# A change to a kernel

A Trainium2 kernel in raw Bass. Each change is traced through the code before it is run; then its result is given, and at the end why.

## The inputs

From the reference program:

~~~python
D_MODEL = 1024
BATCH = 1
SEQ = 512
DEPTH = 1
DEC_BATCH = 8
DEC_SEQ = 8
PAST_LEN = 2048
PAGE_SIZE = 128
SW_HEADS = 8
SW_KV_HEADS = 2
SW_GROUP = SW_HEADS // SW_KV_HEADS
SW_HEAD_DIM = 64
WINDOW = 128
SW_BLOCK = 128
HG_HEADS = 4
HG_KEY_DIM = 128
HG_VAL_DIM = 128
HG_CHUNK = 64
MEM_LEN = 256
MX_HEADS = 4
MX_HEAD_DIM = 128
SW_Q = SW_HEADS * SW_HEAD_DIM
SW_KV = SW_KV_HEADS * SW_HEAD_DIM
HG_K = HG_HEADS * HG_KEY_DIM
HG_V = HG_HEADS * HG_VAL_DIM
MX_W = MX_HEADS * MX_HEAD_DIM
N_BRANCH = 3
IN_SIZES = (SW_Q, SW_KV, SW_KV, HG_K, HG_K, HG_V, HG_V, MX_W, N_BRANCH * D_MODEL)
IN_WIDTH = sum(IN_SIZES)
IN_OFFSETS = tuple(int(o) for o in np.cumsum(IN_SIZES)[:-1])
D_FF = ((8 * D_MODEL + 3 * 256 - 1) // (3 * 256)) * 256
ALPHA = (2.0 * DEPTH) ** 0.25
BETA = (8.0 * DEPTH) ** -0.25
LN_EPS = 1e-5
RMS_EPS = 1e-6
kernel_name = 'hybrid_swa_sink_hgrn2_memory_decode_step'
~~~

The reference program's inputs, by name, type and shape:

~~~text
x_prompt: float32 [1, 512, 1024]
x_sample: float32 [8, 8, 1024]
cache_k_win: float32 [1, 8, 128, 2, 64]
cache_v_win: float32 [1, 8, 128, 2, 64]
state_hgrn: float32 [1, 8, 4, 128, 128]
cache_mem_k: float32 [1, 8, 256, 4, 128]
cache_mem_v: float32 [1, 8, 256, 4, 128]
mem_prompt: float32 [1, 256, 1024]
ln0_w: float32 [1024]
ln0_b: float32 [1024]
w_in: float32 [1, 1024, 6400]
w_up_sw: float32 [1, 512, 1024]
w_up_hg: float32 [1, 512, 1024]
w_up_mx: float32 [1, 512, 1024]
sw_sinks: float32 [1, 8]
hg_lower_bound: float32 [2, 512]
hg_norm_w: float32 [1, 128]
w_mem_kv: float32 [1, 1024, 1024]
w_o: float32 [1, 1024, 1024]
ln1_w: float32 [1, 1024]
ln1_b: float32 [1, 1024]
w_ffn_in: float32 [1, 1024, 5632]
w_ffn_out: float32 [1, 2816, 1024]
ln2_w: float32 [1, 1024]
ln2_b: float32 [1, 1024]
~~~

## The kernel

This version passes the check below. Parts that the changes do not touch are left out, as marked.

~~~python
from contextlib import ExitStack
import numpy as np
import concourse.bass as bass
from concourse import mybir
F32 = mybir.dt.float32
F32R = mybir.dt.float32r
BF16 = mybir.dt.bfloat16
ALU = mybir.AluOpType
ACT = mybir.ActivationFunctionType
AX = mybir.AxisListType
P = 128
D = 1024
KT = D // P
SEQ, NB, NS = 512, 8, 8
T = SEQ + NB * NS
TH = T // 2
WIN, MEM = 128, 256
NBLK = SEQ // P
FF = 2816
FT_ = FF // P
LN_EPS, RMS_EPS = 1e-5, 1e-6
ALPHA = 2.0 ** 0.25
LEVELS = [64, 32, 16, 8, 4, 2, 1]
SAMPLE_LEVELS = [4, 2, 1]
MASKED = -3.0e37
GATE_OF = (0, 2, 1)
TOKENS = [(P * t, P) for t in range(NBLK)] + [(SEQ, NB * NS)]
C_SK, C_SV, C_HQ, C_HF, C_HI, C_HG, C_MQ, C_GATE = 512, 640, 768, 1280, 1792, 2304, 2816, 3328
# ... lines 29 to 60 left out
def halves_order(tail):
    return [(c, half) for c in range(tail) for half in range(2)] + \
        [(c, 0) for c in range(tail, KT)] + [(c, 1) for c in range(KT - 1, tail - 1, -1)]
O_TAIL, Y_TAIL = 1, 5
Y_PAIRED = [*range(Y_TAIL), KT - 1]
Y_LATE = (2, 3, 4)
Y_EARLY_C = [c for c in range(KT) if c != Y_TAIL]
Y_TURNS = {(("y", KT - 2, 1), 8): (0, range(KT)), (("y", KT - 2, 1), 12): (1, range(KT)),
           (("y", Y_TAIL, 1), 8): (2, Y_EARLY_C), (("y", Y_TAIL, 1), 12): (3, Y_EARLY_C),
           (("y", Y_TAIL, 1), 16): (4, Y_EARLY_C)}
Y_SHARED = (0, 1, 2, 4)
HEAD_TILES = [(kind, h) for kind in ("mq", "hq", "hi") for h in range(4)] + \
    [("hg", 0), ("hg", 1)] + [("hf", h) for h in range(4)] + [("hg", 2), ("hg", 3)]
def ffn_order(j):
    if j == 0:
        return [("fg", 0, 0), ("fu", 0, 0), ("fg", 1, 0), ("fg", 0, 1), ("fu", 0, 1), ("fg", 1, 1)]
    return [("fu", 1, 0), ("fu", 1, 1)]
FIRST_PAIR = 2
PAIRS = FT_ - FIRST_PAIR
KH = KT // 2
PRODUCT_AT = {"P5": 0, "P1": 2, "P2": 4, "P3": 5, "P6": 6, "P7": 8, "P4": 10}
BESIDE_AT = [
# ... lines 83 to 89 left out
EARLY_HI = range(FIRST_PAIR, FIRST_PAIR + 6)
LATE_HI = [j for j in range(FT_) if j not in EARLY_HI]
def pair_steps():
    steps = []
# ... lines 94 to 108 left out
def weight_units():
    units, outs = [], {}
    def unit(name, k0, nk, c0, nc_):
        units.append((name, k0, nk, c0, nc_))
        return len(units) - 1
    def full(kind, idx, name, c0):
        u = unit(name, 0, KT, c0, P)
        for half in range(2):
            outs[kind, idx, half] = [(u, k, k) for k in range(KT)]
    order = []
    def plan(keys):
        order.extend(keys)
    for idx in range(8):
# ... lines 122 to 127 left out
    for kind, idx, c0 in proj:
# ... lines 129 to 141 left out
    last = None
    for c, half in halves_order(O_TAIL):
# ... lines 144 to 148 left out
        for kind, c0 in (("fg", j * P), ("fu", FF + j * P)):
            full(kind, j, "ffn_in", c0)
        plan(ffn_order(j))
    for c, half in halves_order(Y_TAIL):
# ... lines 153 to 156 left out
        parts = []
# ... lines 158 to 164 left out
UNITS, OUTS, ORDER = weight_units()
def schedule():
    steps = [("init",), ("memx", 0), ("x_load",), ("split_hi", 0), ("split_lo", 0), ("memx", 1)]
# ... lines 168 to 171 left out
    def out(key, late=None, extras=()):
# ... lines 173 to 193 left out
    def part(name, i):
        if 0 <= i < len(state["side"]) and state["side"][i] is not None:
            steps.append((name,) + state["side"][i])
# ... lines 197 to 231 left out
        for key in keys[1:]:
# ... lines 233 to 242 left out
    for idx in range(8):
# ... lines 244 to 291 left out
    def summed():
        while pending:
            steps.append(pending.pop(0))
    def mean(ln, tail, half, c):
        return ("mean", ln, half, c, c == 0, c == (tail if half else KT - 1))
    extras = {(KT - 3, 1): [("var", 1, 0)], (KT - 4, 1): [("norm", 1, 0)]}
    for c, half in halves_order(O_TAIL):
# ... lines 299 to 321 left out
    for key in ffn_order(1):
# ... lines 323 to 325 left out
    def taken(key):
        n0 = len(steps)
        out(key)
        got = steps[n0:]
        del steps[n0:]
        return got
    for key in [("y",) + x for x in halves_order(Y_TAIL)][:-2]:
        out(key)
    six, five = taken(("y", KT - 2, 1)), taken(("y", Y_TAIL, 1))
    steps += six[:2] + [("y_stats", 0, 0), ("y_stats", 0, 1)] + six[2:4] + [("y_stats", 1, 0), ("y_stats", 1, 1)]
    steps += [("y_norm", 0), six[-1]] + six[4:-1] + [("y_norm", 1)] + five[:-1]
    steps += [("y_stats", t, 0) for t in Y_LATE] + five[-1:]
    steps += [("y_last",)] + [("y_stats", t, 1) for t in Y_LATE] + [("y_norm", t) for t in Y_LATE]
    return steps, number, beside, beside_keys
SCHEDULE, OUT_NO, BESIDE, BESIDE_KEYS = schedule()
MAIN_BANKS = 3
NRAW, NHI = 4, 3
S0_, S1_, T0_, T1_, V_ = 3, 4, 5, 6, 7
MEAN_BANK = (V_, T1_)
SUM_NO = {}
for _s in SCHEDULE:
    if _s[0] == "mean" and not _s[-1] and _s[-2] is False:
        SUM_NO[_s[1], _s[2]] = max(SUM_NO.values(), default=0) + 1
PRODUCT_NO, SNAP_NO, HID_NO, HI_NO, LO_NO, HALF_NO, SILU_NO, COMBINE_NO = ({} for _ in range(8))
# ... lines 350 to 355 left out
Y_NO = {}
# ... lines 357 to 359 left out
def build_decoder_layer(nc, a, outs_):
    ctx = ExitStack()
    with ctx:
        place = {"at": 16512}
        def sb(name, shape, dt, offset=None):
            size = int(np.prod(shape[1:])) * mybir.dt.size(dt)
            if offset is None:
                offset = place["at"]
                place["at"] += -(-size // 32) * 32
            return nc.alloc_sbuf_tensor_at(name, list(shape), dt, offset=offset)
        def sem(name):
            return ctx.enter_context(nc.semaphore(name))
        XH = sb("x_hi", [P, KT, T], F32R)
        XL = sb("x_lo", [P, KT, T], F32R)
        raw0 = place["at"]
        RAW = [sb(f"w_raw{i}", [P, 8, P], F32) for i in range(NRAW)]
        WL = [sb(f"w_lo{i}", [P, 8, P], F32R, raw0 + 4096 * i) for i in range(NRAW)]
        WH = [sb(f"w_hi{i}", [P, 8, P], F32R) for i in range(NHI)]
        IDENT = sb("ident", [P, P], F32)
        ONES = sb("ones", [P, P], F32)
        VEC = sb("vectors", [P, 64], F32)
        SMALL = sb("small", [P, 9], F32)
        SINK = sb("sinks8", [P, 9], F32)
        LB = sb("lower_bound", [P, 8], F32)
        LBT = sb("lower_tmp", [P, 12], F32)
        EPS = sb("eps", [P, 2], F32)
        ST = sb("softmax_stats", [P, 2, 28], F32)
        BNS = sb("bn", [P, 5, 12], F32)
        BNV = sb("bn_mean_var", [P, 5, 2], F32)
        BNR = sb("bn_rstd", [P, 5], F32)
        EBL = sb("exp_b_last", [P, 4, NB], F32)
        EX = [sb(f"exp{i}", [P, TH], F32) for i in range(2)]
        VT = sb("values_to_turn", [P, 4, P], F32, place["at"] - 2 * TH * 4)
        sg0 = place["at"]
        SG = [sb(f"gate{i}", [P, TH], F32) for i in range(4)]
        FT = [sb(f"to_turn{i}", [P, T], F32, sg0 + 4 * T * i) for i in range(2)]
        arena = place["at"]
        MIX = sb("mix", [P, KT, T], F32)
        OSH = sb("branch_hi", [P, 4, T], F32R)
        OSL = sb("branch_lo", [P, 4, T], F32R)
        o = arena
        XP = sb("probs", [P, 2, 4, 2 * P], F32, o); o += 8192
        PT = sb("probs_T", [P, 4, 2, P], F32, o); o += 4096
        NEGD = sb("negd", [P, 2 * P], F32, o); o += 1024
        NEGS = sb("negs", [P, 4, WIN + NB * NS], F32, o); o += 3072
        PTM = sb("probs_T_masked", [P, 4, 2, P], F32, o - 4096)
        RING = [sb(f"mem_ring{i}", [P, 2, 512], F32, o + 4096 * i) for i in range(4)]; o += 16384
        QM = sb("q_masked", [P, NB, 4, 32], F32, o)
        MKTM = sb("mem_k_tokens", [P, 2, 512], F32, o)
        proj0 = place["at"]
        SQ = sb("sq", [P, 4, T], F32)
        MQ = sb("mq", [P, 4, T], F32)
        HQ = sb("hq", [P, 4, T], F32)
        HB = sb("hb", [P, 4, T], F32)
        HK = sb("hk", [P, 4, T], F32)
        HV = sb("hv", [P, NBLK + 1, 512], F32)
        HG = sb("hg", [P, 4, T], F32)
        skv = place["at"]
        SK = sb("sk", [P, T], F32)
        SV = sb("sv", [P, NBLK + 1, P], F32)
        mkv = place["at"]
        MKT = sb("mem_kT", [P, 4, MEM], F32)
        MV = sb("mem_v", [P, 2, 512], F32)
        hq0 = proj0 + 2 * 4 * T * 4
        MX = [sb(f"mem_x{i}", [P, D], F32, hq0 + 4096 * i) for i in range(2)]
        MH = sb("mem_hi", [P, KT, MEM], F32R, hq0 + 8192)
        ML = sb("mem_lo", [P, KT, MEM], F32R, hq0 + 16384)
        hv0 = hq0 + 3 * 4 * T * 4
        XS = [sb(f"x_tokens{i}", [P, D], F32, arena + 4096 * i if i < 3 else hv0 + 4096 * (i - 3))
              for i in range(5)]
        hg0 = hv0 + (NBLK + 1) * 512 * 4
        XT = [sb(f"x_normed{i}", [P, KT, P], F32, hg0 + 4096 * i) for i in range(2)]
        VR = sb("vector_rows", [64, P], F32, hg0 + 8192)
        E = [sb(f"decay{i}", [P, 8, P], F32, proj0 + 4096 * i) for i in range(2)]
        ASB = [sb(f"a_sum{i}", [P, P], F32, proj0 + 8192 + 512 * i) for i in range(2)]
        hs = place["at"]
        AM = sb("a_masked", [P, 8, P], F32)
        EK = sb("decay_k", [P, 8, P], F32)
        EQ = sb("decay_q", [P, 8, P], F32)
        QE = sb("exp_b", [P, P], F32)
        QW = [sb(f"q_exp_b{i}", [P, P], F32) for i in range(3)]
        KTM = [sb(f"k_tokens{i}", [P, P], F32) for i in range(2)]
        RRS = sb("rms_rstd", [P, 8, TH], F32, hs)
        RSQ = sb("rms_squares", [P, 4, TH], F32, hs + 8 * TH * 4)
        MASKS = sb("masks", [P, 8, P], F32)
        MASK_ROWS = MASKS[:].rearrange("p l t -> p (l t)")
        BLOCK_MASK = MASK_ROWS[:, 0:192].rearrange("p (l t) -> p l t", l=6)
        BLOCKS = MASK_ROWS[:, 192:320].rearrange("p (j t) -> p j t", j=4)
        SAMPLE_MASK = MASK_ROWS[:, 320:576].rearrange("p (l t) -> p l t", l=4)
        AM_ROWS = AM[:].rearrange("p l t -> p (l t)")
        AMB, AMC = AM_ROWS[:, 0:192].rearrange("p (l t) -> p l t", l=6), AM_ROWS[:, 192:224]
        RST = sb("reset", [P, T], BF16)
        STATE = sb("state", [P, 4, P], F32)
        KC = sb("win_k", [P, NB, P], F32, hs)
        VC = sb("win_v", [P, NB, P], F32, hs + 4096)
        KTS = sb("win_kT", [P, NB, P], F32, hs + 8192)
        MKB = [sb(f"mem_kT_batch{i}", [P, 4, MEM], F32, hs + 4096 * i) for i in range(2)]
        SKTM = sb("sk_tokens", [P, 2, P], F32, hs + 12288)
        QSB = sb("sample_q", [P, NB, 32], F32, hs + 13312)
        mq0 = proj0 + 4 * T * 4
        SIN = [sb(f"sample_state{i}", [P, NB, P], F32, o) for i, o in enumerate((mkv, mq0))]
        SOUT = [sb(f"sample_state_new{i}", [P, NB, P], F32, o + 4096) for i, o in enumerate((mkv, mq0))]
        VB = [sb(f"v_by_batch{i}", [64, 4, P], F32, o) for i, o in enumerate((skv, hv0))]
        assert place["at"] <= 229368, place["at"]
        MIXH = sb("mix_hi", [P, KT, T], F32R, proj0)
        MIXL = sb("mix_lo", [P, KT, T], F32R, proj0 + KT * T * 4)
# ... lines 466 to 469 left out
        Y = {1: sb("pre_norm", [P, KT, T], F32, y0), 2: sb("pre_norm2", [P, KT, T], F32, 16512 + KT * T * 4)}
        even0, odd0 = arena, proj0 + 2 * KT * T * 4
        SQR = sb("squares", [P, KT, TH], F32, squares0)
        W2ROW = sb("ln2_w_rows", [P, D], F32, odd0)
        B2ROW = sb("ln2_b_rows", [P, D], F32, odd0 + 4096)
        OUTT = [sb(f"out_tokens{i}", [P, D], F32, odd0 + 8192 + 4096 * i) for i in range(4)]
        TSH = sb("x_sum_hi", [P, 4, KH, TH], F32R, proj0)
        TS = sb("x_sum", [P, 4, KH, TH], F32, proj0 + KT * T * 4)
        TSL = sb("x_sum_lo", [P, 4, KH, TH], F32R, proj0 + KT * T * 4)
# ... lines 479 to 481 left out
        PH = [sb(f"pair_hi{i}", [P, 7, KH, P], F32R, o) for i, o in enumerate(pair0["hi"])]
        A0 = [sb(f"gate_weights{i}", [P, KT, P], F32, o) for i, o in enumerate(pair0["a0"])]
        A1 = [sb(f"up_weights{i}", [P, KT, P], F32, o) for i, o in enumerate(pair0["a1"])]
        SS = [sb(f"weight_sums{i}", [P, 3, KH, P], F32, o) for i, o in enumerate(pair0["ss"])]
        A0L = [sb(f"gate_weights_lo{i}", [P, KT, P], F32R, o) for i, o in enumerate(pair0["a0"])]
        A1L = [sb(f"up_weights_lo{i}", [P, KT, P], F32R, o) for i, o in enumerate(pair0["a1"])]
        SSL = [sb(f"weight_sums_lo{i}", [P, 3, KH, P], F32R, o) for i, o in enumerate(pair0["ss"])]
# ... lines 489 to 495 left out
        HID = [sb(f"hidden{j}", [P, T], F32, o) for j, o in enumerate(hid_at)]
        GL = [sb(f"hidden_lo{j}", [P, T], F32R, o) for j, o in enumerate(hid_at)]
# ... lines 498 to 500 left out
        GH = [sb(f"hidden_hi{j}", [P, T], F32R, hi_at[j]) for j in range(FT_)]
        BANK = [ctx.enter_context(nc.psum_tensor(f"bank{i}", [P, 512], F32)) for i in range(8)]
        raw_in = [sem(f"raw_in{i}") for i in range(NRAW)]
        w_hi, w_lo, w_lo_pool, w_used, out_ready = sem("w_hi"), sem("w_lo"), sem("w_lo_pool"), sem("w_used"), sem("out_ready")
        bank_free = [sem(f"bank_free{i}") for i in range(8)]
# ... lines 506 to 526 left out
        vb_ready, state_decayed, kv_stored = (sem(n) for n in ("vb_ready", "state_decayed", "kv_stored"))
        state_in, state_out = ([sem(f"{n}{i}") for i in range(2)] for n in ("state_in", "state_out"))
        rms_sq, rms_sum, rms_rstd, branch_split = (
            sem(n) for n in ("rms_sq", "rms_sum", "rms_rstd", "branch_split"))
        mix_split, y_ready, mean_ready, centered, squared, var_ready, ln_rstd = (
            sem(n) for n in ("mix_split", "y_ready", "mean_ready", "centered", "squared", "var_ready", "ln_rstd"))
        ln_scaled, ln_hi = sem("ln_scaled"), sem("ln_hi")
        y_turned = [sem(f"y_turned{i}") for i in range(2)]
        rows_in, x_whole, y_var, y_std, y_shift = (sem(n) for n in ("rows_in", "x_whole", "y_var", "y_std", "y_shift"))
        z_first, z_second, z_scaled, z_shared = (sem(n) for n in ("z_first", "z_second", "z_scaled", "z_shared"))
        hidden_ready, hidden_hi, hidden_split = (sem(n) for n in ("hidden_ready", "hidden_hi", "hidden_split"))
        bias_step, x_sum, x_sum_hi, x_sum_lo = (sem(n) for n in ("bias_step", "x_sum", "x_sum_hi", "x_sum_lo"))
        gate_in, up_in = ([sem(f"{n}{i}") for i in range(k)] for n, k in (("gate_in", 2), ("up_in", 3)))
# ... lines 540 to 548 left out
        NORMW = VEC[:, 56:57]
# ... lines 550 to 553 left out
        def values_at(u, r):
            return VT[:, r, :] if u[0] == "ws" else XP[:, att_no[u] % 2, 1, 0:P]
        TURNED_NO = {("ws",): 1, ("ms", 0): 2, ("ms", 1): 3}
        hg_units = [s[1:] for s in SCHEDULE if s[0] == "A" and s[1] == "h"]
        hg_no = {u: i for i, u in enumerate(hg_units)}
        first_use, last_use = {}, {}
        for key in ORDER:
# ... lines 561 to 564 left out
        inner_no = {u: i + 1 for i, u in enumerate(inner_uses)}
        def unit_used(eng, u):
            if u in inner_no:
                eng.wait_ge(w_used, inner_no[u])
            else:
                eng.wait_ge(out_ready, OUT_NO[last_use[u][0]] + 1)
        def main_bank(key):
            return OUT_NO[key] % MAIN_BANKS
        bank_use = {}
        def out_saved(eng, key):
            bank, count = bank_use[("out",) + key]
            eng.wait_ge(bank_free[bank], count)
        def raw_of(u):
            return RAW[u % NRAW] if u < UNIT2 else RAW2[(u - UNIT2) % NRAW]
        def lo_of_unit(u):
            return WL[u % NRAW] if u < UNIT2 else WL2[(u - UNIT2) % NRAW]
        def hi_of_unit(u):
            return WH[u % NHI] if u < UNIT2 else WH2[(u - UNIT2) % NHI]
        def product_done(eng, name, q):
            eng.wait_ge(product, PRODUCT_NO[name, q])
        def saved(eng, *what):
            bank, count = bank_use[what]
            eng.wait_ge(bank_free[bank], count)
        b7 = OUT_NO["y", KT - 1, 1] % MAIN_BANKS
        y_banks = {0: (3, 4), 1: (5, 6), 2: (3, 4), 3: (5, 6), 4: (7, b7)}
        def moving(key, k):
            kind, _, half = key
            cols = slice(half * TH, half * TH + TH)
            if kind == "mem":
                return MH[:, k, :], ML[:, k, :]
            if kind[:2] == "up":
                return OSH[:, k, cols], OSL[:, k, cols]
            if kind == "o":
                return MIXH[:, k, cols], MIXL[:, k, cols]
            if kind == "y":
                return GH[k][:, cols], GL[k][:, cols]
            return XH[:, k, cols], XL[:, k, cols]
        def bcast(ap, n):
            return ap.unsqueeze(2).to_broadcast([ap.shape[0], ap.shape[1], n])
        def over(ap, n):
            return ap.unsqueeze(1).to_broadcast([ap.shape[0], n, ap.shape[1]])
        def f32(ap):
            return ap.bitcast(F32)
# ... lines 608 to 628 left out
        def unit_tiles(u):
            return UNITS[u][2] * UNITS[u][4] // P
        EARLY_UNITS = range(4, 10)
        POOL_UNITS = [*EARLY_UNITS]
        VECTOR_UNITS = [u for u in range(len(UNITS)) if u not in POOL_UNITS]
        def split_lo(eng, u):
            eng.wait_ge(w_hi, u + 1)
            n = unit_tiles(u)
            eng.tensor_tensor(lo_of_unit(u)[:, 0:n, :], raw_of(u)[:, 0:n, :], f32(hi_of_unit(u)[:, 0:n, :]),
                              ALU.subtract).then_inc(w_lo_pool if u in POOL_UNITS else w_lo, 1)
        def lo_split(eng, u):
            if u in POOL_UNITS:
                eng.wait_ge(w_lo_pool, POOL_UNITS.index(u) + 1)
            else:
                eng.wait_ge(w_lo, VECTOR_UNITS.index(u) + 1)
        def hg_cols(n):
            return (P * n, P, LEVELS) if n < NBLK else (SEQ, NB * NS, SAMPLE_LEVELS)
        def lo_of(u):
            return P if u[:2] == ("w", 0) else 0
        def keys_free(eng, b):
            eng.wait_ge(memK_turned, b + 1)
            if b >= 2:
                last = b - 2
                if last % 4 < 3:
                    eng.wait_ge(mkb_used, 3 * (last // 4) + last % 4 + 1)
                else:
                    eng.wait_ge(scores_ready, att_no["ms", last // 4] + 1)
        SILU = ("hq", "hg", "fg")
        gate_used_no = {key: i + 1 for i, key in enumerate(k for k in ORDER if k[0][:2] == "up")}
        def sig_dst(key):
            kind, idx, half = key
            cols = slice(half * TH, half * TH + TH)
            if kind in ("hq", "hg", "hf"):
                return {"hq": HQ, "hg": HG, "hf": HB}[kind][:, idx, cols]
            return SG[2 * (idx % 2) + half][:]
        def level_view(ap, m):
            return ap.rearrange("p (b m) -> p b m", m=2 * m)
        block = ctx.enter_context(nc.Block())
        @block.tensor
        def _(pe):
            uses = [0] * 8
            def take(bank, *what):
                if uses[bank]:
                    pe.wait_ge(bank_free[bank], uses[bank])
                uses[bank] += 1
                if what:
                    bank_use[what] = (bank, uses[bank])
                return BANK[bank]
            def main(key):
                kind, idx, half = key
                if kind == "y" and idx in Y_PAIRED:
                    if half == 0:
                        main_pair(idx)
                    return
                bank = take(main_bank(key), "out", *key)
                if kind == "mem":
                    saved(pe, "memx", 1, 0)
                    saved(pe, "memx", 1, 1)
                elif kind[:2] != "up" and kind not in ("o", "fg", "fu", "y"):
                    pe.wait_ge(x_lo_done, 5 if half else 3)
                parts = OUTS[key]
                n = MEM if kind == "mem" else TH
                for i, (u, tile, k) in enumerate(parts):
                    if (key, i) in Y_TURNS:
                        turn_y(*Y_TURNS[key, i])
                    if first_use[u] == (key, i):
                        pe.wait_ge(w_hi, u + 1)
                        lo_split(pe, u)
                    if kind == "fg" and idx == 0:
                        pe.wait_ge(ln_lo[half], k + 1)
# ... lines 699 to 707 left out
                    if last_use[u] == (key, i) and u in inner_no:
                        mm.then_inc(w_used, 1)
                    if i == len(parts) - 1:
                        mm.then_inc(out_ready, 1)
                    if key in BESIDE_KEYS:
                        sample_keys(*BESIDE_KEYS[key], i)
                    if key in BESIDE:
                        if BESIDE[key][0] == "ms":
                            sample_values(BESIDE[key], KT * half + i)
                        else:
                            sample_state_out(BESIDE[key], i, len(parts))
            y_parts = [[0, 0] for _ in TOKENS]
            def turn_y(t, tiles):
                t0, n = TOKENS[t]
                for c in tiles:
                    j = c // 4
                    for half in range(2):
                        if t0 < TH * half + TH and t0 + n > TH * half:
                            pe.wait_ge(y_ready, Y_NO[2, half, c])
                    bank = BANK[y_banks[t][j]] if y_parts[t][j] else take(y_banks[t][j], "yT", t, j)
                    mm = pe.transpose(bank[0:n, P * (c % 4):P * (c % 4) + P], Y[2][:, c, t0:t0 + n], IDENT[:])
                    y_parts[t][j] += 1
                    if y_parts[t][j] == 4:
                        mm.then_inc(y_turned[j], 1)
            def main_pair(c):
                keys = ("y", c, 0), ("y", c, 1)
                banks = [take(main_bank(key), "out", *key) for key in keys]
                parts = OUTS[keys[0]]
                for unit in dict.fromkeys(u for u, _, _ in parts):
                    pe.wait_ge(w_hi, unit + 1)
                    lo_split(pe, unit)
                    for half in range(2):
                        bank = banks[half]
                        for i, (u, tile, k) in enumerate(parts):
                            if u != unit:
                                continue
                            if c == 0 and half == 0:
                                pe.wait_ge(hidden_split, HALF_NO[(k,)])
                            hi, lo = moving(keys[half], k)
                            wh, wl = hi_of_unit(u)[:, tile, :], lo_of_unit(u)[:, tile, :]
                            pe.matmul(bank[:, 0:TH], wh, lo, start=(i == 0), stop=False)
                            pe.matmul(bank[:, 0:TH], wl, hi, start=False, stop=False)
                            mm = pe.matmul(bank[:, 0:TH], wh, hi, start=False, stop=(i == len(parts) - 1))
                            if last_use[u] == (keys[half], i) and u in inner_no:
                                mm.then_inc(w_used, 1)
                        if unit == parts[-1][0]:
                            mm.then_inc(out_ready, 1)
            def pair_product(name, q):
                odd = 3 * (q % 2)
# ... lines 757 to 797 left out
            def ring_tile():
                i = n_ring[0]
                pe.wait_ge(ring_in[i % 4], 16 * (i // 4 + 1))
                n_ring[0] += 1
                return RING[i % 4]
            def turn_keys(b):
                keys = ring_tile()
                for s in range(2):
                    bank = take(T0_ + s, "memK", b, s)
                    for hh in range(2):
                        for c in range(2):
                            h = 2 * s + hh
                            mm = pe.transpose(bank[:, 256 * hh + P * c:256 * hh + P * c + P],
                                              keys[:, c, P * h:P * h + P], IDENT[:])
                mm.then_inc(memK_turned, 1)
# ... lines 813 to 825 left out
            def sample_keys(u, part, i):
                b = 4 * u[1] + 2 * part
                if i == 0:
                    if part:
                        sample_scores(u, 1)
                    turn_keys(b)
                elif i == 5:
                    sample_scores(u, 2 * part)
                    turn_keys(b + 1)
# ... lines 835 to 933 left out
            def turn_values(u):
                no = att_no[u]
                saved(pe, "pvt", no)
                bank = take(T0_, "pv", no)
                for r in range(4 if u[0] == "ws" else 1):
                    mm = pe.transpose(bank[:, P * r:P * r + P], values_at(u, r), IDENT[:])
                mm.then_inc(values_turned, 1)
# ... lines 941 to 1004 left out
            for s in SCHEDULE:
# ... lines 1006 to 1070 left out
                elif what == "rms_sum":
                    h = rest[0]
                    for half in range(2):
                        pe.wait_ge(rms_sq, 2 * h + half + 1)
                        bank = take((V_, T1_)[half], "rms", h, half)
                        pe.matmul(bank[:, 0:TH], ONES[:], RSQ[:, 2 * (h % 2) + half, :], start=True,
                                  stop=True).then_inc(rms_sum, 1)
                elif what == "mean" and rest[-1]:
                    ln, half, c, _, _ = rest
                    bank = take(MEAN_BANK[half], "mean", ln, half)
                    pe.wait_ge(tiles_summed, SUM_NO[ln, half])
                    pe.matmul(bank[:, 0:TH], ONES[:], EX[half][:], start=True, stop=False)
                    pe.wait_ge(y_ready, Y_NO[ln, half, c])
                    pe.matmul(bank[:, 0:TH], ONES[:], Y[ln][:, c, half * TH:half * TH + TH], start=False,
                              stop=True)\
# ... lines 1086 to 1088 left out
                    bank = take(T0_, "var", ln, half)
                    for c in range(KT):
                        pe.wait_ge(squared, 16 * (ln - 1) + 8 * half + c + 1)
                        mm = pe.matmul(bank[:, 0:TH], ONES[:], SQR[:, c, :], start=(c == 0), stop=(c == KT - 1))
                    mm.then_inc(var_ready, 1)
                elif what == "y_last":
                    for t in Y_LATE:
                        turn_y(t, [Y_TAIL])
        @block.sync
        def _(sp):
            sp.dma_start(IDENT[:], a["c_ident"]).then_inc(ident_in, 16)
            for i in range(2):
                sp.dma_start(MX[i][:], a["mem_prompt"][P * i:P * i + P, :]).then_inc(memx_in[i], 16)
            for u in range(UNIT2):
                if u >= NRAW:
                    unit_used(sp, u - NRAW)
                for dst, src in unit_source(u):
                    sp.dma_start(dst, src).then_inc(raw_in[u % NRAW], 16)
            w_ffn = a["w_ffn_in"].rearrange("(k p) n -> p k n", p=P)
            sp.wait_ge(mix_split, 2 * KT)
            for q in range(PAIRS):
                c0 = (FIRST_PAIR + q) * P
                if q >= 3:
                    product_done(sp, "P4", q - 3)
                sp.dma_start(A1[q % 3][:], w_ffn[:, :, FF + c0:FF + c0 + P]).then_inc(up_in[q % 3], 16)
                if q >= 2:
                    product_done(sp, "P2", q - 2)
                sp.dma_start(A0[q % 2][:], w_ffn[:, :, c0:c0 + P]).then_inc(gate_in[q % 2], 16)
            for u in range(UNIT2, len(UNITS)):
                if u >= UNIT2 + NRAW:
                    unit_used(sp, u - NRAW)
                elif u == UNIT2:
                    product_done(sp, "P2", PAIRS - 2)
                else:
                    product_done(sp, "P4", PAIRS - 2)
                for dst, src in unit_source(u):
                    sp.dma_start(dst, src).then_inc(raw_in[u % NRAW], 16)
            for t, (t0, n) in enumerate(TOKENS):
                dst = outs_["y_p"][t0:t0 + n, :] if t0 < SEQ else outs_["y_s"]
                sp.wait_ge(z_first, t + 1)
                sp.dma_start(dst[:, 0:512], OUTT[t % 4][0:n, 0:512]).then_inc(out_dma[t % 4], 16)
                if t in Y_SHARED:
                    sp.wait_ge(z_shared, Y_SHARED.index(t) + 1)
                else:
                    sp.wait_ge(z_second, [i for i in range(len(TOKENS)) if i not in Y_SHARED].index(t) + 1)
                sp.dma_start(dst[:, 512:D], OUTT[t % 4][0:n, 512:D]).then_inc(out_dma[t % 4], 16)
            for i, s in enumerate(out_dma):
                sp.wait_ge(s, 64 if i == 0 else 32)
        @block.gpsimd
        def _(pool):
            def load(sem_, dst, src):
                pool.dma_start(dst, src).then_inc(sem_, 16)
# ... lines 1141 to 1153 left out
            def load_ring(i):
                if 4 <= i < 12:
                    pool.wait_ge(memK_turned, i - 3)
                elif 12 <= i < 15:
                    pool.wait_ge(ring_used, i - 11)
                elif i == 15:
                    pool.wait_ge(pv_ready, att_no["ms", 0] + 1)
                src = a["mem_k_s"] if i < 8 else a["mem_v_s"]
                load(ring_in[i % 4], RING[i % 4][:], src[i % 8].rearrange("(c p) n -> p c n", p=P))
# ... lines 1163 to 1212 left out
            def load_states(h):
                load(state_in[h % 2], SIN[h % 2][:], a["state_in"][:, h].rearrange("b d e -> d b e"))
# ... lines 1215 to 1217 left out
            for s in SCHEDULE:
# ... lines 1219 to 1251 left out
                elif s[0] == "mean" and not s[4] and not s[5]:
                    _, ln, half, c, _, _ = s
                    pool.wait_ge(y_ready, Y_NO[ln, half, c])
                    second = last_sum[half] == 0
                    if not second:
# ... lines 1257 to 1284 left out
        def _(act):
# ... lines 1286 to 1288 left out
            def wait_gate_free(key):
                kind, idx, half = key
                if kind == "fg":
                    return
                if idx >= 2:
                    act.wait_ge(gate_used, gate_used_no["up" + kind[4], idx - 2, half])
                elif kind != "gate0":
                    act.wait_ge(gate_used, gate_used_no["up" + str(int(kind[4]) - 1), KT - 2 + idx, half])
            def step(ins):
                steps[0] += 1
                ins.then_inc(act_step, 1)
                act.wait_ge(act_step, steps[0])
            def copy(dst, src):
                return act.activation(dst, src, ACT.Copy)
            def main(key):
# ... lines 1304 to 1308 left out
                if kind == "mem":
                    act.wait_ge(out_ready, no + 1)
                    dst = MKT[:, idx, :] if idx < 4 else FT[idx % 2][:, 0:MEM]
                    copy(dst, BANK[b][:, 0:MEM]).then_inc(bank_free[b], 1)
                elif kind in ("sq", "mq", "sk", "sv", "hi"):
                    act.wait_ge(out_ready, no + 1)
                    dst = {"sq": SQ, "mq": MQ}[kind][:, idx, cols] if kind in ("sq", "mq") else \
                        (SK[:, cols] if kind == "sk" else FT[idx % 2][:, cols])
                    copy(dst, bank).then_inc(bank_free[b], 1)
                elif kind == "hf":
                    act.wait_ge(out_ready, no + 1)
                    if ex_use[half]:
                        act.wait_ge(ex_free[half], ex_use[half])
                    ex_use[half] += 1
                    act.activation(EX[half][:], bank, ACT.Exp, scale=-1.0).then_inc(bank_free[b], 1)
                elif kind in SILU or kind[:4] == "gate":
                    act.wait_ge(out_ready, no + 1)
                    if kind == "fg" and idx == 0:
                        act.wait_ge(ln_lo[half], KT)
# ... lines 1328 to 1331 left out
            def save_sample_keys(batches):
                for b in batches:
                    keys_free(act, b)
                    copy(MKB[b % 2][:, 0:2, :].rearrange("p h t -> p (h t)"), BANK[T0_][:, :])\
                        .then_inc(bank_free[T0_], 1)
# ... lines 1337 to 1355 left out
            def save_probs_T(u):
# ... lines 1357 to 1371 left out
                else:
                    c0 = lo_of(u) // P
                    for i in range(2):
                        src = BANK[T0_ + i][:, :].rearrange("p (a c t) -> p a c t", a=2, c=2)
                        copy(PT[:, 2 * i:2 * i + 2, c0:2, :], src[:, :, c0:2, :]).then_inc(bank_free[T0_ + i], 1)
            def save_values(u):
                kind, no = u[0], att_no[u]
# ... lines 1379 to 1392 left out
            def save_turned_values(u):
                act.wait_ge(values_turned, TURNED_NO[u])
                bank = BANK[T0_]
                if u[0] == "ws":
                    for kv in range(2):
                        rows = slice(64 * kv, 64 * kv + 64)
                        src = bank[rows, :].rearrange("p (b c j i) -> p c b j i", b=NB, c=2, j=4)[:, kv]
                        ins = copy(SQ[rows, :, SEQ:T].rearrange("p j (b i) -> p b j i", b=NB), src)
                else:
                    c0 = SEQ + 32 * u[1]
                    ins = copy(MQ[:, :, c0:c0 + 32], bank[:, 0:P].rearrange("p (h t) -> p h t", h=4))
                ins.then_inc(bank_free[T0_], 1)
# ... lines 1405 to 1426 left out
            def save_decayed_keys(u):
                no = hg_no[u]
                w = hg_cols(u[1])[1]
                act.wait_ge(kT_ready, no + 1)
                copy(KTM[no % 2][0:w, :], BANK[T0_][0:w, 0:P]).then_inc(bank_free[T0_], 1)
            def split(u):
                act.wait_ge(raw_in[u % NRAW], raw_full[u])
                if UNIT2 <= u < UNIT2 + NHI:
                    product_done(act, "P6" if u == UNIT2 else "P4", PAIRS - 2)
                elif u >= NHI:
                    unit_used(act, u - NHI)
                n = unit_tiles(u)
                copy(hi_of_unit(u)[:, 0:n, :], raw_of(u)[:, 0:n, :]).then_inc(w_hi, 1)
            def pair_split(group, q):
                ph = PH[q % 2]
# ... lines 1442 to 1654 left out
        def _(dve):
# ... lines 1656 to 1658 left out
            def step(ins):
                steps[0] += 1
                ins.then_inc(dve_step, 1)
                dve.wait_ge(dve_step, steps[0])
            def main(key):
# ... lines 1664 to 1686 left out
                elif kind[:2] == "up":
                    dve.wait_ge(out_ready, OUT_NO[key] + 1)
                    gate = SG[2 * (idx % 2) + half][:]
                    out_saved(dve, ("gate" + kind[2], idx, half))
# ... lines 1691 to 1695 left out
                    if kind == "up0":
                        dve.engine_nop().then_inc(gate_used, 1)
                    else:
                        dve.tensor_tensor(mix, mix, gate, ALU.add).then_inc(gate_used, 1)
                elif kind == "fu":
                    dve.wait_ge(out_ready, OUT_NO[key] + 1)
                    gate = SG[2 * (idx % 2) + half][:]
                    out_saved(dve, ("fg", idx, half))
                    dve.scalar_tensor_tensor(out=HID[idx][:, cols], in0=gate, scalar=0.5, in1=bank, op0=ALU.mult,
                                             op1=ALU.mult).then_inc(bank_free[b], 1)
                elif kind == "y":
                    y = Y[2][:, idx, cols]
                    dve.tensor_tensor(y, f32(XL[:, idx, cols]), f32(XH[:, idx, cols]), ALU.add).then_inc(x_whole, 1)
                    dve.wait_ge(out_ready, OUT_NO[key] + 1)
                    dve.wait_ge(x_whole, Y_NO[2, half, idx] - 2 * KT)
                    dve.scalar_tensor_tensor(out=y, in0=y, scalar=ALPHA, in1=bank, op0=ALU.mult, op1=ALU.add)\
                        .then_inc(bank_free[b], 1)
                    out_saved(dve, key)
                    dve.engine_nop().then_inc(y_ready, 1)
                elif kind == "o":
                    dve.wait_ge(out_ready, OUT_NO[key] + 1)
                    if key == ("o", 0, 0):
                        dve.wait_ge(prompt_state_out, 16)
# ... lines 1719 to 1722 left out
                    dve.scalar_tensor_tensor(out=y, in0=f32(XH[:, idx, cols]), scalar=ALPHA, in1=y,
                                             op0=ALU.mult, op1=ALU.add).then_inc(y_ready, 1)
            def x_sums(i):
                x = [[Y[1][:, KH * kk:KH * kk + KH, half * TH:half * TH + TH] for half in range(2)] for kk in range(2)]
# ... lines 1727 to 1772 left out
            def pair_low(group, q):
# ... lines 1774 to 1783 left out
                else:
                    out, x, hi = A1L[q % 3][:, :, :], A1[q % 3][:, :, :], ph[:, 2:4].rearrange("p s k n -> p (s k) n")
                dve.tensor_tensor(out, x, f32(hi), ALU.subtract).then_inc(pair_lo, 1)
            def pair_sum(name, q):
                odd = 3 * (q % 2)
                cols = slice(TH, T)
                if name == "C11":
# ... lines 1791 to 1794 left out
                    saved(dve, "C11", q)
                    dve.engine_nop().then_inc(summed_c11, 1)
                elif name == "C12":
                    product_done(dve, "P3", q)
# ... lines 1799 to 1801 left out
                    saved(dve, "C12", q)
                    dve.engine_nop().then_inc(summed_c12, 1)
                else:
                    product_done(dve, "P7", q)
# ... lines 1806 to 1808 left out
            def norm_lo(half, c):
                cols = slice(half * TH, half * TH + TH)
                dve.wait_ge(ln_hi, KT * half + c + 1)
                dve.scalar_tensor_tensor(out=XL[:, c, cols], in0=Y[1][:, c, cols], scalar=vec["ln1_b"][:, c:c + 1],
                                         in1=f32(XH[:, c, cols]), op0=ALU.add, op1=ALU.subtract)\
                    .then_inc(ln_lo[half], 1)
            def save_sample_keys(batches):
                for b in batches:
                    keys_free(dve, b)
                    dve.tensor_copy(MKB[b % 2][:, 2:4, :].rearrange("p h t -> p (h t)"), BANK[T1_][:, :])\
                        .then_inc(bank_free[T1_], 1)
# ... lines 1820 to 1856 left out
            def softmax_divide(u):
# ... lines 1858 to 1872 left out
                x = XP[:, no % 2, 0:ns, lo:w]
                dve.tensor_tensor(x, x, bcast(st[:, 24:24 + ns], w - lo), ALU.mult).then_inc(p_ready, 1)
            window_units = [u for u in att_units if u[0][0] == "w"]
            n_window_exps = {u: i + 1 for i, u in enumerate(window_units)}
# ... lines 1877 to 1944 left out
            for s in SCHEDULE:
# ... lines 1946 to 2024 left out
                elif what == "pair_hidden":
# ... lines 2026 to 2032 left out
                    else:
# ... lines 2034 to 2037 left out
                        dve.wait_ge(bank_free[bank], count)
                        dve.engine_nop().then_inc(hidden_ready, 1)
                elif what == "hidden_lo":
                    j = rest[0]
# ... lines 2042 to 2058 left out
                elif what == "rms_squares":
                    h = rest[0]
                    if h == 0:
                        for hh in range(4):
                            saved(dve, "ho", hg_no["h", NBLK, hh])
                        dve.wait_ge(kT_ready, len(hg_units))
                    if h >= 2:
                        dve.wait_ge(rms_sum, 2 * h - 2)
# ... lines 2067 to 2078 left out
                elif what == "branch":
                    br, j = rest
                    if j == 0:
                        if br == 0:
                            saved(dve, "pv", n_att - 1)
                        else:
                            dve.wait_ge(out_ready, OUT_NO[f"up{br - 1}", KT - 1, 1] + 1)
                    src = (SQ, MQ, HQ)[br][:, j, :]
                    step(dve.tensor_copy(OSH[:, j, :], src))
# ... lines 2088 to 2117 left out
                            .then_inc(ln_scaled, 1)
                        if ln == 1 and c >= 2:
                            norm_lo(half, c - 2)
                    if ln == 1:
                        norm_lo(half, KT - 2)
                        norm_lo(half, KT - 1)
                elif what == "y_stats":
                    t, j = rest
                    n = TOKENS[t][1]
                    dve.wait_ge(y_turned[j], t + 1)
                    ins = dve.bn_stats(BNS[0:n, t, 6 * j:6 * j + 6], BANK[y_banks[t][j]][0:n, :])
                    if j:
                        step(ins)
                        dve.bn_aggr(BNV[0:n, t, :], BNS[0:n, t, :]).then_inc(y_var, 1)
                elif what == "y_norm":
                    t = rest[0]
                    n = TOKENS[t][1]
# ... lines 2135 to 2152 left out
def kernel(x_prompt, x_sample, cache_k_win, cache_v_win, state_hgrn, cache_mem_k, cache_mem_v, mem_prompt,
# ... lines 2154 to 2185 left out
    for name, value in data.items():
        value = np.ascontiguousarray(value)
        arrays[f"in_{name}"] = value
        ins[name] = nc.dram_tensor(f"in_{name}", value.shape, mybir.dt.from_np(value.dtype),
                                   kind="ExternalInput").ap()
    for name, shape in shapes.items():
        outs[name] = nc.dram_tensor(f"out_{name}", shape, F32, kind="ExternalOutput").ap()
# ... lines 2193 to 2202 left out
~~~

## The check

Each version is built for the chip and then run in the instruction-level simulator with its race detector on. The run must end, and the outputs must be finite and agree with the reference within bounds. A version can fail by a data race, a semaphore race, a deadlock, NaN or inf, wrong values, a read of memory that it has not written, or a refusal by the build. The simulator fills memory that was never written with NaN and refuses most reads of bytes that still belong to an earlier tile.

## Change 1, to the kernel above

~~~diff
--- before.py
+++ after.py
@@ -64,6 +64,7 @@
 O_TAIL, Y_TAIL = 1, 5
 Y_PAIRED = [*range(Y_TAIL), KT - 1]
 Y_LATE = (2, 3, 4)
+Y_CUT = 3 * P - TH
 Y_EARLY_C = [c for c in range(KT) if c != Y_TAIL]
 Y_TURNS = {(("y", KT - 2, 1), 8): (0, range(KT)), (("y", KT - 2, 1), 12): (1, range(KT)),
            (("y", Y_TAIL, 1), 8): (2, Y_EARLY_C), (("y", Y_TAIL, 1), 12): (3, Y_EARLY_C),
@@ -334,8 +335,9 @@
     six, five = taken(("y", KT - 2, 1)), taken(("y", Y_TAIL, 1))
     steps += six[:2] + [("y_stats", 0, 0), ("y_stats", 0, 1)] + six[2:4] + [("y_stats", 1, 0), ("y_stats", 1, 1)]
     steps += [("y_norm", 0), six[-1]] + six[4:-1] + [("y_norm", 1)] + five[:-1]
-    steps += [("y_stats", t, 0) for t in Y_LATE] + five[-1:]
-    steps += [("y_last",)] + [("y_stats", t, 1) for t in Y_LATE] + [("y_norm", t) for t in Y_LATE]
+    steps += [("y_stats", 2, 0)] + five[-1:] + [("y_stats", 2, 1), ("y_norm", 2)]
+    steps += [("y_stats", t, 0) for t in (3, 4)] + [("y_rest",), ("y_last",)]
+    steps += [("y_stats", t, 1) for t in (3, 4)] + [("y_norm", t) for t in (3, 4)]
     return steps, number, beside, beside_keys
 SCHEDULE, OUT_NO, BESIDE, BESIDE_KEYS = schedule()
 MAIN_BANKS = 3
@@ -530,6 +532,7 @@
             sem(n) for n in ("rms_sq", "rms_sum", "rms_rstd", "branch_split"))
         mix_split, y_ready, mean_ready, centered, squared, var_ready, ln_rstd = (
             sem(n) for n in ("mix_split", "y_ready", "mean_ready", "centered", "squared", "var_ready", "ln_rstd"))
+        first_part, y_first = sem("first_part"), sem("y_first")
         ln_scaled, ln_hi = sem("ln_scaled"), sem("ln_hi")
         y_turned = [sem(f"y_turned{i}") for i in range(2)]
         rows_in, x_whole, y_var, y_std, y_shift = (sem(n) for n in ("rows_in", "x_whole", "y_var", "y_std", "y_shift"))
@@ -687,6 +690,9 @@
                 elif kind[:2] != "up" and kind not in ("o", "fg", "fu", "y"):
                     pe.wait_ge(x_lo_done, 5 if half else 3)
                 parts = OUTS[key]
+                if key == ("y", Y_TAIL, 1):
+                    main_last(key, bank, parts)
+                    return
                 n = MEM if kind == "mem" else TH
                 for i, (u, tile, k) in enumerate(parts):
                     if (key, i) in Y_TURNS:
@@ -722,6 +728,8 @@
                 for c in tiles:
                     j = c // 4
                     for half in range(2):
+                        if t == 2 and half and c == Y_TAIL:
+                            continue
                         if t0 < TH * half + TH and t0 + n > TH * half:
                             pe.wait_ge(y_ready, Y_NO[2, half, c])
                     bank = BANK[y_banks[t][j]] if y_parts[t][j] else take(y_banks[t][j], "yT", t, j)
@@ -729,6 +737,28 @@
                     y_parts[t][j] += 1
                     if y_parts[t][j] == 4:
                         mm.then_inc(y_turned[j], 1)
+            def main_last(key, bank, parts):
+                for sub, (c0, c1) in enumerate(((0, Y_CUT), (Y_CUT, TH))):
+                    for i, (u, tile, k) in enumerate(parts):
+                        if sub == 0 and i == 8:
+                            turn_y(2, Y_EARLY_C)
+                        elif sub and i in (8, 12):
+                            turn_y(*Y_TURNS[key, i + 4])
+                        elif sub and i == 6:
+                            pe.wait_ge(y_first, 1)
+                            turn_y(2, [Y_TAIL])
+                        if sub == 0 and first_use[u] == (key, i):
+                            pe.wait_ge(w_hi, u + 1)
+                            lo_split(pe, u)
+                        hi, lo = (x[:, c0:c1] for x in moving(key, k))
+                        wh, wl = hi_of_unit(u)[:, tile, :], lo_of_unit(u)[:, tile, :]
+                        last = i == len(parts) - 1
+                        pe.matmul(bank[:, c0:c1], wh, lo, start=(i == 0), stop=False, skip_group_check=True)
+                        pe.matmul(bank[:, c0:c1], wl, hi, start=False, stop=False, skip_group_check=True)
+                        mm = pe.matmul(bank[:, c0:c1], wh, hi, start=False, stop=last, skip_group_check=True)
+                        if sub and last_use[u] == (key, i) and u in inner_no:
+                            mm.then_inc(w_used, 1)
+                    mm.then_inc(out_ready if sub else first_part, 1)
             def main_pair(c):
                 keys = ("y", c, 0), ("y", c, 1)
                 banks = [take(main_bank(key), "out", *key) for key in keys]
@@ -1092,7 +1122,7 @@
                         mm = pe.matmul(bank[:, 0:TH], ONES[:], SQR[:, c, :], start=(c == 0), stop=(c == KT - 1))
                     mm.then_inc(var_ready, 1)
                 elif what == "y_last":
-                    for t in Y_LATE:
+                    for t in (3, 4):
                         turn_y(t, [Y_TAIL])
         @block.sync
         def _(sp):
@@ -1706,6 +1736,12 @@
                 elif kind == "y":
                     y = Y[2][:, idx, cols]
                     dve.tensor_tensor(y, f32(XL[:, idx, cols]), f32(XH[:, idx, cols]), ALU.add).then_inc(x_whole, 1)
+                    if key == ("y", Y_TAIL, 1):
+                        dve.wait_ge(first_part, 1)
+                        dve.wait_ge(x_whole, Y_NO[2, half, idx] - 2 * KT)
+                        dve.scalar_tensor_tensor(out=y[:, 0:Y_CUT], in0=y[:, 0:Y_CUT], scalar=ALPHA, in1=bank[:, 0:Y_CUT],
+                                                 op0=ALU.mult, op1=ALU.add).then_inc(y_first, 1)
+                        return
                     dve.wait_ge(out_ready, OUT_NO[key] + 1)
                     dve.wait_ge(x_whole, Y_NO[2, half, idx] - 2 * KT)
                     dve.scalar_tensor_tensor(out=y, in0=y, scalar=ALPHA, in1=bank, op0=ALU.mult, op1=ALU.add)\
@@ -2121,6 +2157,15 @@
                     if ln == 1:
                         norm_lo(half, KT - 2)
                         norm_lo(half, KT - 1)
+                elif what == "y_rest":
+                    key = ("y", Y_TAIL, 1)
+                    bank = main_bank(key)
+                    y = Y[2][:, Y_TAIL, TH + Y_CUT:T]
+                    dve.wait_ge(out_ready, OUT_NO[key] + 1)
+                    dve.scalar_tensor_tensor(out=y, in0=y, scalar=ALPHA, in1=BANK[bank][:, Y_CUT:TH], op0=ALU.mult,
+                                             op1=ALU.add).then_inc(bank_free[bank], 1)
+                    out_saved(dve, key)
+                    dve.engine_nop().then_inc(y_ready, 1)
                 elif what == "y_stats":
                     t, j = rest
                     n = TOKENS[t][1]
~~~

### Trace

1. The diff, hunk by hunk.
- Constants: `Y_CUT = 3 * P - TH`. TH = 576/2 = 288, so Y_CUT = 96.
- Schedule tail: `y_stats 2,0`, then `five[-1:]`, `y_stats 2,1`, `y_norm 2`, stats j=0 for t=3,4, new `y_rest`, `y_last`, stats j=1 and norms for 3,4.
- Semaphores: `first_part` and `y_first`.
- PE `main`: key ("y",5,1) goes to `main_last` and returns.
- `turn_y`: for t=2, half 1, c=5 the `y_ready` wait is skipped.
- `main_last`: columns 0:96, then 96:288, of one bank, with turns in between.
- `y_last` on PE: t = 3, 4 only.
- DVE `main`: for the key, waits `first_part`, updates y[:, 0:96], increments `y_first`, returns.
- DVE `y_rest`: waits `out_ready`, updates columns 384:576 of Y[2] tile 5, increments `bank_free` and `y_ready`.

2. Column geometry. Half 1 covers tokens 288..575. Token tile 2 covers 256..383, so its half-1 share is half columns 0..95, which is 0:Y_CUT. `TH + Y_CUT` = 384, so `y_rest` writes 384..575, the tokens of tiles 3 and 4. The two parts meet with no gap and no overlap.

3. Do the y_ready counts still match? `halves_order(5)` ends (7,1), (6,1), (5,1), so Y_NO[2,1,5] is the last count whether that increment comes from `main` or from `y_rest`. Nothing else increments `y_ready` in between on the printed lines. `SUM_NO` and `MEAN_BANK` are not touched. This closes.

4. Does turn 2 read finished data? It reads `Y[2][:, c, 256:384]`. For c in `Y_EARLY_C` both halves are waited for. For c=5, half 0 is waited for through `y_ready`, and half 1 columns 0:96 through `pe.wait_ge(y_first, 1)`, attached to the DVE instruction that writes them. The earlier `x_whole` write of all 288 columns is waited for by `dve.wait_ge(x_whole, ...)` before that instruction. `y_rest` follows in DVE order, after the same wait, and writes disjoint columns. This closes.

5. Deadlock, traced. PE sub 0: i=0..7 matmuls, i=8 turns c = 0,1,2,3,4,6,7 for t=2. Banks (3,4) were used by t=0, whose `y_norm 0` precedes this key on DVE. After c=3, `y_parts[2][0]` = 4 and `y_turned[0]` reaches 3. DVE's `y_stats 2,0` waits exactly for that. After i=21 `first_part` becomes 1. DVE main then runs and sets `y_first` = 1. PE sub 1 stops at i=6 until then, turns c=5, so `y_turned[1]` reaches 3 and `y_stats 2,1` passes.
 At i=8 sub 1 looks up `Y_TURNS[key, 12]`, giving t=3 into banks (5,6), last held by t=1, normed before. At i=12 it looks up [key, 16], giving t=4 into (7, b7). `y_turned[0]` reaches 4 and 5. Then `out_ready`, `y_rest`, `y_ready`, and `y_last` turns tile 5 for t=3,4. No cycle appears.

6. Weight residence: sub 1 reads every unit again. The w tiles for 22 k tiles need at least three units of at most 8 tiles, with NHI = 3 slots. With three units all stay resident, since `w_used` is incremented only when `sub` is 1. The unit layout is in `weight_units`, left out; with more than three units the fourth split would wait on a later increment. The printed lines do not decide this. Sub 0 does all the `w_hi` and low-split waits at first use, so sub 1 reads loaded data.

7. Accumulation bits. Sub 0 opens with start on columns 0:96 and finishes before sub 1 starts. Sub 1's start clears the bits of the whole 2 KiB bank but not the data, as the Trainium skill's PSUM page states. No later matmul adds to columns 0:96, so their sums stay. Every sub 1 matmul names 96:288 only, and its i=0 first matmul covers all of those. The values are right. The turns between matmuls go to other banks: b7 is the bank of ("y",7,1), two outputs before this key, and so differs modulo 3.

8. What does DVE do to the main bank while PE is in sub 1? The PE stream after sub 0's last matmul is: `mm.then_inc(first_part, 1)`, then immediately sub 1, i=0, `pe.matmul(bank[:, 96:288], wh, lo, start=True...)`. No wait stands between them. The first wait on DVE is at i=6, so 6 × 3 = 18 matmuls of 192 columns are free to run.
 DVE, released by `dve.wait_ge(first_part, 1)`, issues `scalar_tensor_tensor(... in1=bank[:, 0:Y_CUT] ...)`, a PSUM read of the same bank over all 128 partitions. PE writes that bank on the same partitions at that time.

9. Does disjointness of columns clear this? The bytes do not overlap: 0..383 against 384..1151. The PSUM page says disjoint columns do not help: a TensorE write and a VectorE access to one bank × quadrant at once raise PSUM_COLLISION, and guarding must be by bank × quadrant. All four quadrants are shared here. In raw Bass no layer adds the missing wait; `first_part` orders only the sub 0 writes before the read. The read is ordered before matmul i=6 of sub 1 by `y_first`, but against i=0..5 nothing orders it in either direction.

10. Could timing keep them apart? Before the key's wait DVE has only the `x_whole` add and the earlier stats, whose inputs exist since sub 0, i=8. So DVE is likely parked at `first_part` and reads right when PE starts sub 1. If DVE were late, PE would block at i=6, and matmuls 0..5 would be finished; that is a lucky order, not enforced. The overlap is the purpose of the split.

11. Remaining places. `y_rest` reads the bank after `out_ready`, which the last matmul of sub 1 raises, so no collision there. `bank_free` for this bank is incremented once, matching the single `take`. `first_part` and `y_first` have one increment and one wait each, so no semaphore ambiguity. Operands are legal: one PSUM tensor input, F32 SBUF output. OUTT tile 2 is served in the t=0..4 order of the sync engine.

12. Weighing. Values, counts and progress hold on the printed lines, with the unit layout the only unseen point. The fault found is the unordered VectorE read of bank columns 0:96 against TensorE writes of columns 96:288 in the same bank and quadrants. The forecast is that the race detector reports a PSUM bank conflict; the remaining doubt is whether it judges by bank or by bytes.

Verdict before the run: it fails with a data race (chance of passing: 22 in 100).

### Result

The version failed with a data race.

~~~text
PsumBankConflict: PSUM bank conflict (core 0): DVE READ(bank0) and the earlier PE WRITE(bank0) both use PSUM bank 0, partitions 0-31, and nothing orders them: the earlier instruction is PE instruction #7651 and engine DVE is only synchronized with PE instructions through #7633.
Prior Instruction I-9299 :  PE Matmult out=[dt.float32@bank0_set+96:[[512, 128], [1, 192]]] in=[dt.float32r@hidden_hi5_242_set+384:[[576, 128], [1, 192]], dt.float32r@w_hi_out0_190_set+640:[[1024, 128], [1, 128]]] start_tensor_calc=False stop_tensor_calc=False tile_size=(128, 128) tile_position=(0, 0) 
Current Instruction I-14641 : DVE TensorScalarPtr wait:S[x_whole]>=16 out=[dt.float32@pre_norm2_155_set+3168:[[4608, 128], [1, 96]]] in=[dt.float32@pre_norm2_155_set+3168:[[4608, 128], [1, 96]], 1.189207115002721, dt.float32@bank0_set:[[512, 128], [1, 96]]] op0=AluOpType.mult reverse0=False op1=AluOpType.add reverse1=False apply_transpose=False is_tensor_scalar_addr=False is_scalar_tensor_tensor=True is_tensor_tensor_scan=False negate_second_output=False  update:S[y_first]++1
~~~

## Trying a fix

Step 8, with step 9's rule, found this fault. The DVE READ of `bank0` columns 0 to 95, updating `y_first`, meets PE #7651, whose output starts at column 96. DVE is synchronized through #7633; the 18 matmuls between are `sub` 1's `i` = 0 to 5. A repair must hold all 18 behind `y_first`.

~~~diff
--- before.py
+++ after.py
@@ -745,6 +745,7 @@
                         elif sub and i in (8, 12):
                             turn_y(*Y_TURNS[key, i + 4])
+                        elif sub and i == 0:
+                            pe.wait_ge(y_first, 1)
                         elif sub and i == 6:
-                            pe.wait_ge(y_first, 1)
                             turn_y(2, [Y_TAIL])
                         if sub == 0 and first_use[u] == (key, i):
~~~

The read now follows `first_part` and precedes every `sub` 1 matmul; `turn_y(2, [Y_TAIL])` at `i == 6` stays behind the same wait. DVE needs only the `sub` 0 turn before its read, so no cycle arises. The reported matmul belongs to `sub` 1, so `sub` 0 got all its weights. Remaining doubt: the earlier `y_norm` of tile 2 may write `OUTT[2]` over bytes the matmuls still read, since the left-out offsets do not show this. Chance of passing: 84 in 100.

The patched version passed the check.

The patched version passed: with the wait at `i == 0`, the read and the `sub` 1 matmuls are ordered (not run on a chip). The patch cures the fault and gives up the overlap of the read with `i` = 0 to 5. The forecast's "DVE needs only the `sub` 0 turn before its read" is false: DVE also waits for `first_part` and `x_whole`. Its `OUTT[2]` doubt was a guess at left-out offsets. Its "A repair must hold all 18 behind `y_first`" is too strict: matmuls of `sub` 1 that wrote another free bank would not meet the read either.

## Why change 1 failed

Guarding in PSUM goes by bank × quadrant, not by address: that rule stands in the Trainium skill's PSUM page, and the check objects on the same ground. The original kernel read this bank only after `out_ready`, raised by the key's last matmul, so no write to it was left to meet the read.

On a chip, if the two overlap, the page gives `PSUM_COLLISION`, status 1004, and mostly wrong data for the reader (not run).

The trace in hindsight. The forecast of the trace was right, and steps 8 and 9 decided it. Step 10 is false in "DVE has only the `x_whole` add and the earlier stats": the schedule also puts `("y_norm", 0)`, `six[-1]`, likely the update of that key, and `("y_norm", 1)` before it, so how DVE was timed there was partly a guess. Step 6 rested on the left-out `weight_units`, and said so; the patched version ran to its end with that layout. Step 12's doubt, whether the detector "judges by bank or by bytes", is settled: by bank and partitions. Step 12 is false in "the unit layout the only unseen point": the body of `y_norm` and the offsets in `hid_at`, on which the earlier `y_norm` of tile 2 also depends, are left out too.

To carry over. When one accumulation is split so that another engine reads its first columns early, check that the matmuls of the next columns go to another PSUM bank or quadrant, or are ordered before or after that read; disjoint columns in one bank and quadrant do not protect.
